# A change to a kernel

A Trainium2 kernel in raw Bass. Each change is traced through the code before it is run; then its result is given, and at the end why.

## The inputs

From the reference program:

~~~python
D_MODEL = 2048
BATCH = 1
SEQ = 256
DEPTH = 2
DIFF_HEADS = 8
DIFF_QK_DIM = 64
DIFF_V_DIM = 128
DIFF_WIDTH = DIFF_HEADS * DIFF_V_DIM
MLA_HEADS = 8
MLA_Q_RANK = 512
MLA_KV_RANK = 512
MLA_NOPE_DIM = 128
MLA_ROPE_DIM = 64
MLA_V_DIM = 128
MLA_WIDTH = MLA_HEADS * MLA_V_DIM
MIX_WIDTH = DIFF_WIDTH + MLA_WIDTH
IN_SIZES = (
    DIFF_HEADS * 2 * DIFF_QK_DIM,
    DIFF_HEADS * 2 * DIFF_QK_DIM,
    DIFF_WIDTH,
    DIFF_WIDTH,
    MLA_Q_RANK,
    MLA_KV_RANK,
    MLA_ROPE_DIM,
    MLA_WIDTH,
)
IN_WIDTH = sum(IN_SIZES)
ROPE_THETA = 10000.0
NUM_BUCKETS = 32
MAX_DISTANCE = 128
BLOCK_Q = 128
EPS = 1e-6
NEG_INF = -1e30
DEPTH_2 = 1
N_MEM = 256
D_MIX = D_MODEL
D_CONV = 3 * D_MIX // 8
D_POOL = 3 * D_MIX // 8
D_XATT = D_MIX // 4
CONV_HEAD_DIM = 128
CONV_HEADS = D_CONV // CONV_HEAD_DIM
CONV_WIDTH = 3
POOL_WINDOWS = (2, 4, 8, 16)
POOL_GROUPS = len(POOL_WINDOWS)
POOL_GROUP_DIM = D_POOL // POOL_GROUPS
XATT_HEADS = 4
XATT_HEAD_DIM = D_XATT // XATT_HEADS
def setup_inputs(seed=0):
    out = dict(first_inputs(seed))
    for name, value in second_inputs(seed + 1).items():
        if name != "x":
            out[name + "_2"] = value
    return out
def setup_inputs(seed=0):
    import zlib
    import numpy as np
    out = dict(_drawn_inputs(seed))
    spreads = {}
    factors = {'diff_subln_g': 5.209,
     'mla_q_norm_g': 8.0,
     'mla_kv_norm_g': 8.0,
     'g_mem_2': 8.0,
     'ffn_conv_b_2': 22.634,
     'pool_scale_2': 7.294,
     'g_ffn_2': 4.304}
    for name, (base, spread) in spreads.items():
        noise = np.random.default_rng([zlib.crc32(name.encode()), seed]).standard_normal(out[name].shape)
        drawn = base * np.exp(spread * noise) if base else spread * noise
        out[name] = __import__('jax').numpy.asarray(drawn.astype(out[name].dtype))
    for name, factor in factors.items():
        out[name] = (out[name] * factor).astype(out[name].dtype)
    return out
~~~

## The kernel

This version passes the check below. Parts that the changes do not touch are left out, as marked.

~~~python
import math
from contextlib import ExitStack
import numpy as np
import concourse.bass as bass
from concourse import mybir
from concourse.alu_op_type import AluOpType as ALU
F32 = mybir.dt.float32
F32R = mybir.dt.float32r
BF16 = mybir.dt.bfloat16
I32 = mybir.dt.int32
ACT = mybir.ActivationFunctionType
AX_X = mybir.AxisListType.X
P = 128
SEQ = 256
T = SEQ // P
D = 2048
KT = D // P
LAYERS = 2
# ... lines 19 to 47 left out
FT = D_FF // P
TAPS = 3
UNIT = 1024
RING = 4
LEAD = 3
U_MEM = 16
# ... lines 54 to 60 left out
G_NORM = 0
# ... lines 62 to 65 left out
G_POOL = G_KV + LAYERS * 4
# ... lines 67 to 80 stand in the diff
DIFF_TB = [2, 3, 4, 7, 8, 11, 12, 13]
# ... lines 82 to 133 left out
QKV_END = [max(j for j in QKV_ROWS if QKV[j][2] == c) for c in range(6)]
# ... lines 135 to 152 left out
N_PIECES = sum(len(pieces) for pieces in POOL_PIECES)
# ... lines 154 to 156 left out
    ident = np.eye(P, dtype=np.float32)
# ... lines 158 to 179 left out
def build(nc, dram, out):
    k_tiled = lambda w: w.rearrange("l (k p) n -> p (l k) n", p=P)
    w_in, w_uq, w_ukv, w_out = (k_tiled(dram[n]) for n in ("w_in", "w_uq", "w_ukv", "w_out"))
    w_kv2, w_in2, w_out2, w_up2, w_down2 = (
        k_tiled(dram[n]) for n in ("w_kv_2", "w_in_2", "w_out_2", "w_up_2", "w_down_2"))
    by_token = lambda a: a.rearrange("b (t p) d -> p (b t) d", p=P)
# ... lines 186 to 189 left out
    with ctx:
        def sb(name, shape, dt=F32, stack=ctx):
            return stack.enter_context(nc.sbuf_tensor("sb_" + name, shape, dt))
        def sem(name):
            return ctx.enter_context(nc.semaphore(name))
        ident = sb("ident", [P, P])
        par_ffn = sb("par_ffn", [P, TAPS + 1, FFN_ROWS])
        stage = sb("stage", [P, RING, UNIT])
        w_hi = sb("w_hi", [P, RING, UNIT], F32R)
        w_lo = sb("w_lo", [P, RING, UNIT], F32R)
# ... lines 200 to 205 left out
        xT = sb("xT", [P, KT, 2, SEQ], F32R)
        par = sb("par", [P, G_ALL])
        turn_f32 = sb("turn_f32", [P, 2, 512])
# ... lines 209 to 211 left out
        rstd = sb("rstd", [P, T])
        newton_v = sb("newton_v", [P, 16])
        newton_t = sb("newton_t", [P, 16])
        junk = sb("junk", [P, 512], BF16)
# ... lines 216 to 221 stand in the diff
        aux = ctx.enter_context(nc.psum_tensor("aux", [P, 4, 512], F32))
# ... lines 223 to 225 left out
        staged = [sem(f"staged{i}") for i in range(RING)]
        hi_ready = sem("hi_ready")
        lo_ready = sem("lo_ready")
        unit_used = sem("unit_used")
# ... lines 230 to 243 stand in the diff
        x_squared, c_squared, o_squared = sem("x_squared"), sem("c_squared"), sem("o_squared")
        c_rstd = sem("c_rstd")
        key_zeroed = sem("key_zeroed")
# ... lines 247 to 251 left out
        z_silu, gated = sem("z_silu"), sem("gated")
# ... lines 253 to 276 left out
        class Steps:
            def __init__(self, eng, semaphore, base=0):
                self.eng, self.semaphore, self.base, self.n = eng, semaphore, base, 0
            def __call__(self, ins):
                self.n += 1
                ins.then_inc(self.semaphore, 1)
                self.eng.wait_ge(self.semaphore, self.base + self.n)
        blocks4 = lambda ap: ap.rearrange("p (k t) -> p k t", k=4)
        blocks2 = lambda ap: ap.rearrange("p (k t) -> p k t", k=2)
        wide = lambda ap, n: ap.unsqueeze(2).broadcast_to([ap.shape[0], ap.shape[1], n])
        again = lambda ap, n: ap.unsqueeze(1).broadcast_to([ap.shape[0], n, ap.shape[1]])
        def token_part(tile_, c, t, h):
            return tile_[:, 4 * c:4 * c + 4, h, t * P:(t + 1) * P]
        def load(sp, base, j, src, n, last_in_slot=None):
# ... lines 291 to 295 left out
        def round_unit(act, quads, j, unstaged=0, size=UNIT):
            act.wait_ge(staged[j % RING], quads * 16 + (j // RING + 1 - unstaged) * 16)
            if not (isinstance(quads, int) and 4 * quads + j < RING):
                act.wait_ge(unit_used, quads * 4 + (j - RING + 1))
            act.activation(w_hi[:, j % RING, 0:size], stage[:, j % RING, 0:size], ACT.Copy).then_inc(hi_ready, 1)
        def rest_unit(dve, base, j, size=UNIT):
            dve.wait_ge(hi_ready, base + (j + 1))
            dve.tensor_tensor(w_lo[:, j % RING, 0:size], stage[:, j % RING, 0:size],
                              w_hi[:, j % RING, 0:size].bitcast(F32), ALU.subtract).then_inc(lo_ready, 1)
# ... lines 305 to 317 left out
        def product_rows(pe, base, j, lhs, k0, nk, n, pair, first, last, before_tile1=None):
# ... lines 319 to 370 left out
        def multiplied(eng, base, j):
            eng.wait_ge(unit_used, base + (j + 1))
        def evacuate_scaled(dve, base, j, pair, n, dst, scale):
            multiplied(dve, base, j)
            for t in range(T):
                ins = dve.tensor_scalar(dst(t), acc[:, 2 * pair + t, 0:n], scale[:, t:t + 1], None, ALU.mult)
            ins.then_inc(acc_free[pair], 1)
# ... lines 378 to 383 left out
        def turn(pe, use, src, bank=0, ahead=0):
            if not (isinstance(use, int) and use <= ahead):
                pe.wait_ge(tb_free, use - ahead)
            for i in range(4):
                mm = pe.transpose(aux[:, bank, i * P:(i + 1) * P], src(i), ident[:, :])
            mm.then_inc(tb_filled, 1)
        def x_block(c, t):
            return lambda i: x[:, t, (4 * c + i) * P:(4 * c + i + 1) * P]
        def turn_scale(dve, use, split, gains, slot=0, bank=0, blocks=blocks4):
            dve.wait_ge(tb_filled, use + 1)
            if not (isinstance(split, int) and split <= 0):
                dve.wait_ge(turn_lo, split)
            dve.tensor_tensor(blocks(turn_f32[:, slot, :]), blocks(aux[:, bank, :]), wide(gains, 512 // gains.shape[1]),
                              ALU.mult)\
               .then_inc(tb_free, 1)
        def turn_round(act, use, dst, slot=0, blocks=blocks4):
            act.wait_ge(tb_free, use + 1)
            act.activation(dst, blocks(turn_f32[:, slot, :]), ACT.Copy).then_inc(turn_hi, 1)
        def turn_rest(dve, turned, dst_hi, dst_lo, slot=0, blocks=blocks4):
            dve.wait_ge(turn_hi, turned + 1)
            dve.tensor_tensor(dst_lo, blocks(turn_f32[:, slot, :]), dst_hi.bitcast(F32), ALU.subtract)\
               .then_inc(turn_lo, 1)
# ... lines 406 to 412 left out
        def rsqrt(step, dve, y, s, n, mean_of, done=None):
            v, t = newton_v[:, 0:n], newton_t[:, 0:n]
            step(dve.tensor_scalar(v, s, 1.0 / mean_of, EPS, ALU.mult, ALU.add))
            step(dve.tensor_scalar(y.bitcast(I32), v.bitcast(I32), -0.5, 1597463007.0, ALU.mult, ALU.add))
            for i in range(3):
                step(dve.tensor_tensor(t, y, y, ALU.mult))
                step(dve.scalar_tensor_tensor(out=t, in0=t, scalar=-0.5, in1=v, op0=ALU.mult, op1=ALU.mult))
                last = dve.scalar_tensor_tensor(out=y, in0=t, scalar=1.5, in1=y, op0=ALU.add, op1=ALU.mult)
                if i == 2 and done is not None:
                    last.then_inc(done, 1)
                else:
                    step(last)
# ... lines 425 to 433 left out
        def x_rstd(step, dve, squares, done=None):
# ... lines 435 to 437 left out
        def square_x(step, act, c, tiles=range(T)):
            for t in tiles:
                step(act.activation(junk[:, :], x[:, t, c * 512:(c + 1) * 512], ACT.Square,
                                    accum_out=sumsq_x[:, t, c:c + 1]))
        mixing = ExitStack()
        mT = sb("mT", [P, KT, 2, SEQ], F32R, mixing)
# ... lines 444 to 446 left out
        b1 = lambda name, shape, dt=F32: sb(name, shape, dt, block1)
        qa = b1("qa", [P, T, WIDTH])
        kz = b1("kz", [P, T, 2 * WIDTH])
        qb = b1("qb", [P, T, UQ_WIDTH])
# ... lines 451 to 461 left out
        inv_sum = b1("inv_sum", [P, 4])
# ... lines 463 to 470 stand in the diff
        qkv_lo = mT[:, 4:8, :, :].rearrange("p k h t -> p (k h t)").rearrange("p (s n) -> p s n", n=UNIT)
# ... lines 472 to 477 left out
        q_tmp = kz[:, :, 512:640].rearrange("p a (h e) -> p a h e", e=ROPE // 2)
# ... lines 479 to 484 stand in the diff
        table = kvb[0:BUCKETS, 1, 1024:1032]
# ... lines 486 to 494 stand in the diff
        half2 = b2("half2", [P, 2, SEQ])
# ... lines 496 to 500 left out
        mkv = b2("mkv", [P, T, 2 * D_XATT])
# ... lines 502 to 643 left out
                dve.tensor_tensor(b21, b22, b21, ALU.add).then_inc(qkv_sums_ready, 1)
# ... lines 645 to 661 stand in the diff
                        return w[:, bass.ds(layer * tiles + nk * i, nk), c0 if not isinstance(c0, int)
                                 else slice(c0, c0 + n)]
# ... lines 664 to 669 left out
                    def load_qkv_pair(n):
# ... lines 671 to 676 left out
                        else:
                            sp.wait_ge(unit_used, base - 16)
                        for part, src in enumerate((crossed_in(layer, 2 * i, 2 * third, 1),
                                                    crossed_in(layer, 2 * i, 2 * third + 1, -1))):
                            sp.dma_start(qkv_pair(n)[:, part, :].rearrange("p (k n) -> p k n", n=512), src)\
# ... lines 682 to 687 stand in the diff
                            if first + 4 == j:
# ... lines 689 to 701 left out
                    for c in range(4):
                        for i in range(8):
                            load(sp, base, U_QKV + 32 + 8 * c + i,
                                 rows(w_in, KT, i, 2, (COL_ZA if c < 2 else COL_ZB) + (c % 2) * 512), 512)
# ... lines 706 to 711 stand in the diff
                for c in range(4):
# ... lines 713 to 742 left out
                for t, ready, count, cols in ((0, final_row, 2, slice(0, 2 * 512)), (0, final_last, 2, slice(2 * 512, D)),
                                              (1, final_row, 1, slice(0, 512)), (1, final_last, 1, slice(3 * 512, D)),
                                              (1, final_last, 2, slice(2 * 512, 3 * 512))):
                    sp.wait_ge(ready[t], count)
                    sp.dma_start(by_token(out)[:, t, cols], x[:, t, cols]).then_inc(stored, 16)
# ... lines 748 to 757 stand in the diff
                pool.dma_start(onehot, dram["c_onehot"]).then_inc(bias_loaded, 16)
                pool.dma_start(table, dram["rel_bias_table"]).then_inc(bias_loaded, 16)
                pool.dma_start(future, dram["c_future"]).then_inc(bias_loaded, 16)
# ... lines 761 to 766 stand in the diff
# ... lines 767 to 770 left out
# ... lines 771 to 777 stand in the diff
# ... lines 778 to 791 left out
                    for t in range(T):
# ... lines 793 to 803 left out
                        last = pool.tensor_tensor(dst[:, :, :, h2:ROPE], dst[:, :, :, h2:ROPE], q_tmp, ALU.add)
# ... lines 805 to 819 left out
                for i, (tile_, p0, n) in enumerate(sum(POOL_PIECES, [])):
                    pool.dma_start(pool_w[p0:p0 + n, i, :], w_rows[tile_ * P + p0:tile_ * P + p0 + n, :])\
                        .then_inc(mix_loaded, 16)
                pool.wait_ge(lo_ready, U4 + (SEVEN_FIRST[-2] + 4))
# ... lines 824 to 869 stand in the diff
                    tb0 = layer * TB_LAYER + TB_PRO
                    gain0 = layer * GAIN_LAYER + TURNS_PRO
# ... lines 872 to 958 left out
                    def qkv_seven(j):
# ... lines 960 to 967 left out
                        qkv_passes(acc[:, 0, :], near(1, 0), j + 1, 0).then_inc(unit_used, 1)
                        pe.wait_ge(lo_ready, base + (j + 3))
                        qkv_passes(m_fifth, mixed(0), j + 2, 0, first, last)
                        qkv_passes(m_seventh, mixed(3), j + 2, 1, first, last).then_inc(unit_used, 1)
# ... lines 972 to 997 stand in the diff
# ... lines 998 to 1125 left out
                for u in range(U_MIX):
# ... lines 1127 to 1134 left out
                    if u == 10:
# ... lines 1136 to 1141 stand in the diff
                        pool_matmul(POOL_OUT.index(u))
# ... lines 1143 to 1223 left out
                for t in range(T):
                    o = acc[:, 2 + t, :]
                    for j in range(DOWN_TAIL, U_DOWN):
# ... lines 1227 to 1229 left out
                        for k in range(2):
# ... lines 1231 to 1234 left out
                            mm = pe.matmul(o, a_lo, hi[:, k, :], start=False, stop=(i, k) == (FT // 2 - 1, 1))
# ... lines 1236 to 1268 stand in the diff
                    tb0 = layer * TB_LAYER + TB_PRO
# ... lines 1270 to 1340 left out
                    for u in range(U_QKV):
                        if u - 4 in QKV_LAST_SEVEN:
                            third = QKV_LAST_SEVEN.index(u - 4) + 1
                            multiplied(act, quads * 4, u - 1)
                            act.activation(qkv_part(2 * third, 0), m_first, ACT.Copy).then_inc(m_copied, 1)
                        for j in qkv_ahead(u):
                            if j < U_QKV:
# ... lines 1348 to 1357 stand in the diff
                    for u in range(32):
# ... lines 1359 to 1399 left out
                    for u in range(32):
# ... lines 1401 to 1404 left out
                        if c > 0 and i in (2, 3):
                            turn_round(act, tb0 + (X_TB + 2 * (c - 1) + i - 2), token_part(xT, c - 1, i - 2, 0))
# ... lines 1407 to 1412 stand in the diff
                    act.activation(half[:, :, :], acc[:, 2 * pair:2 * pair + 2, SEQ:2 * SEQ], ACT.Copy)\
# ... lines 1414 to 1438 left out
                for u in range(U_MIX):
# ... lines 1440 to 1443 left out
                    if 4 <= u < 8:
                        act.wait_ge(x_normed, u - 3)
                        square_x(x_step, act, u - 4)
# ... lines 1447 to 1452 stand in the diff
                        act.activation(mkT[:, 2 * g:2 * g + 2, :].rearrange("p h k -> p (h k)"), tb,
                                       ACT.Copy).then_inc(tb_free, 1)
# ... lines 1455 to 1530 left out
                act.dma_start(by_token(out)[:, 1, 512:2 * 512], x[:, 1, 512:2 * 512]).then_inc(stored, 16)
# ... lines 1532 to 1553 stand in the diff
                                           xT[:, 2 * i:2 * i + 2, 1, :].bitcast(F32), ALU.add))
# ... lines 1555 to 1559 left out
                    step(dve.tensor_tensor(fourth, a12, second, ALU.subtract))
# ... lines 1561 to 1590 stand in the diff
                        step(dve.tensor_tensor(par[:, G_MIX:G_MIX + KT], par[:, G_MIX:G_MIX + KT], par[:, G_FIN:G_ALL],
                                               ALU.mult))
                    if j == 6:
                        dve.wait_ge(bias_filled, 1)
                        dve.tensor_tensor(bias_e, acc[0:HEADS, 2, 0:SEQ + P], future, ALU.add).then_inc(bias_read, 1)
                        for l in range(LAYERS):
                            for i in range(2):
                                ins = dve.tensor_tensor_reduce(out=dot_tmp, in0=lam_raw[:, l, 2 * i, :],
                                                               in1=lam_raw[:, l, 2 * i + 1, :], scale=1.0, scalar=0.0,
                                                               op0=ALU.mult, op1=ALU.add,
                                                               accum_out=dots[:, 2 * l + i:2 * l + i + 1])
                                if (l, i) == (LAYERS - 1, 1):
# ... lines 1603 to 1615 stand in the diff
                            step(dve.tensor_tensor(neg_lam[:, l:l + 1], dots[:, 2 * l + 1:2 * l + 2],
# ... lines 1617 to 1623 stand in the diff
                    tb0 = layer * TB_LAYER + TB_PRO
                    gain0 = layer * GAIN_LAYER + TURNS_PRO
# ... lines 1626 to 1714 left out
                    for j in range(U_QKV):
# ... lines 1716 to 1724 left out
                        if j == 1:
                            step(dve.tensor_scalar(lam_l[:, 0:1], neg_lam[:, bass.ds(layer, 1)], 1.0, None, ALU.mult))
# ... lines 1727 to 1744 stand in the diff
# ... lines 1745 to 1775 left out
                    for u in range(32):
# ... lines 1777 to 1780 left out
                        if c > 0 and i in (2, 3):
                            k = 2 * (c - 1) + i - 2
                            turn_scale(dve, tb0 + (X_TB + k), gain0 + (6 + k),
# ... lines 1784 to 1789 stand in the diff
# ... lines 1790 to 1802 left out
                def conv_taps(y, u, tap, done=None):
# ... lines 1804 to 1807 left out
                    for d in (1, 2):
                        last = dve.scalar_tensor_tensor(out=y[:, d:SEQ], in0=u[:, 0:SEQ - d], scalar=tap[2 - d],
# ... lines 1810 to 2109 left out
def kernel(**arrays):
# ... lines 2111 to 2122 stand in the diff
    out = nc.dram_tensor("out", [1, SEQ, D], F32, kind="ExternalOutput")
# ... lines 2124 to 2127 left out
~~~

## The check

Each version is built for the chip and then run in the instruction-level simulator with its race detector on. The run must end, and the outputs must be finite and agree with the reference within bounds. A version can fail by a data race, a semaphore race, a deadlock, NaN or inf, wrong values, a read of memory that it has not written, or a refusal by the build. The simulator fills memory that was never written with NaN and refuses most reads of bytes that still belong to an earlier tile.

## Change 1, to the kernel above

~~~diff
--- before.py
+++ after.py
@@ -67,14 +67,13 @@
 G_CONV = G_POOL + CT
 G_MEM = G_CONV + TAPS * CT
 G_SUBLN = G_MEM + KT
-G_ROWS = G_SUBLN + LAYERS
-G_FIN = G_ROWS
+G_FIN = G_SUBLN + LAYERS
 G_ALL = G_FIN + KT
 FFN_ROWS = 2 * FT
-assert G_ROWS <= P and FFN_ROWS <= P
-TURNS_PRO = 2 * 8 - 2
-WARM = (12, 4)
+TURNS_PRO = -2
+WARM = 18
 TB_PRO = TURNS_PRO
+BY_PARTS = 3
 TB_LAYER = 38
 GAIN_LAYER = 12
 TURN_LAYER = 20
@@ -216,6 +215,8 @@
         sumsq_o = sb("sumsq_o", [P, HEADS * T])
         rstd_o = sb("rstd_o", [P, HEADS * T])
         sumsq_m = sb("sumsq_m", [P, T, 4])
+        sumsq_m2 = sb("sumsq_m2", [P, T])
+        rstd_m = sb("rstd_m", [P, T])
         gain_c = sb("gain_c", [P, 8])
         neg_lam = sb("neg_lam", [P, LAYERS])
         acc = ctx.enter_context(nc.psum_tensor("acc", [P, 4, 512], F32))
@@ -230,14 +231,18 @@
         acc_free = [sem("acc_free0"), sem("acc_free1")]
         tb_filled, tb_free = sem("tb_filled"), sem("tb_free")
         turn_hi, turn_lo = sem("turn_hi"), sem("turn_lo")
-        par_loaded, rows_loaded = sem("par_loaded"), sem("rows_loaded")
+        par_loaded, first_loaded, warm_ready = sem("par_loaded"), sem("first_loaded"), sem("warm_ready")
+        first_hi, first_lo = sem("first_hi"), sem("first_lo")
+        mem_hi, mem_lo, x_hi, x_lo = sem("mem_hi"), sem("mem_lo"), sem("x_hi"), sem("x_lo")
+        x_turned = [sem(f"x_turned{g}") for g in range(8)]
+        mem_rows = [sem(f"mem_rows{c}") for c in range(4)]
+        mkv_scaled = sem("mkv_scaled")
         x_loaded = [sem(f"x_loaded{c}") for c in range(4)]
         mem_loaded = [sem(f"mem_loaded{g}") for g in range(8)]
-        ident_loaded, bias_loaded, consts_loaded = sem("ident_loaded"), sem("bias_loaded"), sem("consts_loaded")
+        bias_loaded, consts_loaded = sem("bias_loaded"), sem("consts_loaded")
         bias_out, bias_back, kv_out = sem("bias_out"), sem("bias_back"), sem("kv_out")
         mix_loaded, gfin_loaded, stored = sem("mix_loaded"), sem("gfin_loaded"), sem("stored")
         gmid_loaded = sem("gmid_loaded")
-        par_filled, par_read = sem("par_filled"), sem("par_read")
         bias_filled, bias_read = sem("bias_filled"), sem("bias_read")
         dots_ready, exp_dots = sem("dots_ready"), sem("exp_dots")
         m_squared = sem("m_squared")
@@ -463,8 +468,6 @@
         mix_f = b1("mix_f", [P, 2])
         sumsq_c = b1("sumsq_c", [P, 4])
         rstd_c = b1("rstd_c", [P, 4])
-        sumsq_m2 = b1("sumsq_m2", [P, T])
-        rstd_m = b1("rstd_m", [P, T])
         dots = b1("dots", [P, 2 * LAYERS])
         seven_x = b1("seven_x", [P, QKV_MIXED, 2, 4 * P], F32R)
         qkv_hi = mT[:, 0:4, :, :].rearrange("p k h t -> p (k h t)").rearrange("p (s n) -> p s n", n=UNIT)
@@ -479,6 +482,8 @@
         key_sum = qb[:, 0, 2 * RANK:2 * RANK + SEQ]
         key_fold = qb[:, 1, 2 * RANK:2 * RANK + ROPE]
         mem = kz
+        raw_T = kz[:, :, :].rearrange("p a n -> p (a n)").rearrange("p (k t) -> p k t", t=SEQ)
+        warm = turn_f32[:, 0, 0:P]
         mem_kv1 = qa
         lam_raw = kvb[:, 1, 0:LAYERS * 4 * DQ].rearrange("p (l j d) -> p l j d", l=LAYERS, j=4)
         onehot = kvb[0:BUCKETS, 1, 640:1024]
@@ -486,9 +491,6 @@
         future = kvb[0:HEADS, 1, 1032:1416]
         bias_e = kvb[0:HEADS, 1, 1416:1800]
         dot_tmp = kvb[:, 1, 1800:1864]
-        par_rows = qb[0:G_ROWS, 0, 0:P]
-        ffn_rows = qb[0:FFN_ROWS, 0, P:P + (TAPS + 1) * P]
-        fin_rows = qb[0:KT, 0, (TAPS + 2) * P:(TAPS + 3) * P]
         block1.close()
         block2 = ExitStack()
         b2 = lambda name, shape, dt=F32: sb(name, shape, dt, block2)
@@ -645,17 +647,19 @@
         with nc.Block() as block:
             @block.sync
             def _(sp):
-                sp.dma_start(ident[:, :], dram["c_ident"]).then_inc(ident_loaded, 16)
-                sp.dma_start(par_rows, dram["par_rows"]).then_inc(par_loaded, 16)
-                for j in range(U_MEM):
+                sp.dma_start(stage[:, 0, 0:512], w_kv2[:, 0, 0:512]).then_inc(first_loaded, 16)
+                sp.dma_start(stage[:, 0, 512:UNIT], w_kv2[:, 1, 0:512]).then_inc(staged[0], 16)
+                for j in range(1, U_MEM):
                     c, k = j // 8, 2 * (j % 8)
                     if j < 8:
-                        cols = slice(j * 256, (j + 1) * 256)
-                        sp.dma_start(mem[:, :, cols], by_token(dram["mem_2"])[:, :, cols]).then_inc(mem_loaded[j], 16)
+                        sp.dma_start(raw_T[:, 2 * j:2 * j + 2, :], dram["mem_T"][:, 2 * j:2 * j + 2, :])\
+                          .then_inc(mem_loaded[j], 16)
                     load(sp, 0, j, w_kv2[:, k:k + 2, c * 512:(c + 1) * 512], 512)
-                    if 7 <= j < 11:
-                        cols = slice((j - 7) * 512, (j - 6) * 512)
-                        sp.dma_start(x[:, :, cols], by_token(dram["x"])[:, :, cols]).then_inc(x_loaded[j - 7], 16)
+                    if j >= 8:
+                        g = j - 8
+                        sp.wait_ge(mem_lo, 2 * g + 2)
+                        sp.dma_start(raw_T[:, 2 * g:2 * g + 2, :], dram["x_T"][:, 2 * g:2 * g + 2, :])\
+                          .then_inc(x_turned[g], 16)
                 for layer in range(LAYERS):
                     base = layer * U_LAYER + U_MEM
                     def rows(w, tiles, i, nk, c0, n=512):
@@ -682,6 +686,9 @@
                               .then_inc(qkv_pair_staged[n % 2], 16)
                     for r, j in enumerate(QKV_ROWS):
                         load_qkv_rows(r)
+                        if layer == 0 and 4 <= r < 8:
+                            cols = slice((r - 4) * 512, (r - 3) * 512)
+                            sp.dma_start(x[:, :, cols], by_token(dram["x"])[:, :, cols]).then_inc(x_loaded[r - 4], 16)
                         if r == 10:
                             load_qkv_pair(0)
                         for n, first in enumerate(QKV_SEVENS[:-1]):
@@ -706,6 +713,11 @@
                     for c in range(4):
                         for i in range(8):
                             load(sp, base, U_QKV + 64 + 8 * c + i, rows(w_out, KT, i, 2, c * 512), 512)
+                            if layer == 0 and c == 1 and i % 2 == 1:
+                                sp.wait_ge(gated, 8)
+                                cols = slice(i // 2 * 512, (i // 2 + 1) * 512)
+                                sp.dma_start(mem[:, :, cols], by_token(dram["mem_2"])[:, :, cols])\
+                                  .then_inc(mem_rows[i // 2], 16)
                 for n, tile_ in enumerate(MIX_TILES):
                     for i in range(4):
                         load(sp, U2, 4 * n + i, w_in2[:, 4 * i:4 * i + 4, tile_ * P:tile_ * P + 256], 256)
@@ -748,10 +760,9 @@
                 sp.wait_ge(stored, 96)
             @block.gpsimd
             def _(pool):
+                pool.memset(warm, 0.0).then_inc(warm_ready, 1)
+                pool.wait_ge(warm_ready, 1)
                 pool.wait_ge(staged[1], 16)
-                pool.dma_start(ffn_rows.rearrange("r (j p) -> r j p", p=P),
-                               dram["ffn_rows"].rearrange("j r p -> r j p")).then_inc(rows_loaded, 16)
-                pool.dma_start(fin_rows, dram["final_norm_g"].rearrange("(k p) -> k p", p=P)).then_inc(rows_loaded, 16)
                 pool.dma_start(kvb[:, 1, 0:LAYERS * 4 * DQ],
                                dram["diff_lambda"].rearrange("l j d -> (l j d)").partition_broadcast(P))\
                     .then_inc(bias_loaded, 16)
@@ -761,6 +772,8 @@
                 pool.dma_start(causal[:, :], dram["c_causal"]).then_inc(consts_loaded, 16)
                 pool.dma_start(rope[:, :, :], dram["c_rope"].rearrange("(t p) n -> p t n", p=P))\
                     .then_inc(consts_loaded, 16)
+                pool.dma_start(ident[:, :], dram["c_ident"]).then_inc(consts_loaded, 16)
+                pool.dma_start(par_ffn[:, :, :], dram["par_ffn"]).then_inc(consts_loaded, 16)
                 pool.memset(krz[ROPE:P, 0, :], 0.0).then_inc(key_zeroed, 1)
                 pool.memset(krz[0:ROPE, 1, :], 0.0).then_inc(key_zeroed, 1)
                 pool.wait_ge(key_zeroed, 2)
@@ -771,7 +784,7 @@
                 pool.wait_ge(acc_free[0], 1)
                 pool.wait_ge(acc_free[1], 1)
                 pool.dma_start(kv_dram, mem_kv1[:, :, :]).then_inc(kv_out, 16)
-                pool.wait_ge(consts_loaded, 32)
+                pool.wait_ge(consts_loaded, 64)
                 for layer in range(LAYERS):
                     pairs = layer * (C_LAYER // 2) + C_MEM // 2
                     step = Steps(pool, pool_step, layer * 19)
@@ -824,46 +837,54 @@
                 pool.dma_start(gfin[:, :], dram["g_final_2"].partition_broadcast(P)).then_inc(gfin_loaded, 16)
             @block.tensor
             def _(pe):
-                pe.wait_ge(ident_loaded, 16)
-                pe.wait_ge(par_loaded, 16)
-                pe.transpose(acc[:, 2, 0:G_ROWS], par_rows, ident[0:G_ROWS, 0:G_ROWS]).then_inc(par_filled, 1)
-                def turn_in(g):
-                    if g < 8:
-                        pe.wait_ge(mem_loaded[g], 16)
-                        turn(pe, g, lambda i: mem[:, i % 2, (2 * g + i // 2) * P:(2 * g + i // 2 + 1) * P], g % 4, 3)
-                    else:
-                        c = (g - 8) // 2
-                        pe.wait_ge(x_loaded[c], 16)
-                        turn(pe, g, x_block(c, g % 2), g % 4, 3)
-                for g in range(2):
-                    turn_in(g)
-                    for i in range(WARM[g]):
-                        pe.transpose(acc[:, 3, 0:P], ident[:, :], ident[:, :])
-                for j in range(U_MEM):
+                pe.wait_ge(warm_ready, 1)
+                for i in range(WARM):
+                    pe.matmul(acc[:, 3, 0:P], warm, warm, start=True, stop=True)
+                def first_product():
+                    hi, lo = (w[:, 0, :].rearrange("p (k n) -> p k n", n=512) for w in (w_hi, w_lo))
+                    for k in range(2):
+                        m_hi, m_lo = (lambda t, h=h: mT[:, k, h, t * P:(t + 1) * P] for h in range(2))
+                        pe.wait_ge(hi_ready if k else first_hi, 1)
+                        pe.wait_ge(mem_hi, k + 1)
+                        for t in range(T):
+                            pe.matmul(acc[:, t, :], m_hi(t), hi[:, k, :], start=k == 0, stop=False)
+                        pe.wait_ge(lo_ready if k else first_lo, 1)
+                        for t in range(T):
+                            pe.matmul(acc[:, t, :], m_hi(t), lo[:, k, :], start=False, stop=False)
+                        pe.wait_ge(mem_lo, k + 1)
+                        for t in range(T):
+                            mm = pe.matmul(acc[:, t, :], m_lo(t), hi[:, k, :], start=False, stop=False)
+                    mm.then_inc(unit_used, 1)
+                def product_by_parts(j):
+                    hi, lo = (w[:, j % RING, :].rearrange("p (k n) -> p k n", n=512) for w in (w_hi, w_lo))
+                    both = [(k, t) for k in range(2) for t in range(T)]
+                    m_part = lambda k, h, t: mT[:, 2 * j + k, h, t * P:(t + 1) * P]
+                    pe.wait_ge(hi_ready, j + 1)
+                    pe.wait_ge(mem_hi, 2 * j + 2)
+                    for k, t in both:
+                        pe.matmul(acc[:, t, :], m_part(k, 0, t), hi[:, k, :], start=False, stop=False)
+                    pe.wait_ge(mem_lo, 2 * j + 2)
+                    for k, t in both:
+                        pe.matmul(acc[:, t, :], m_part(k, 1, t), hi[:, k, :], start=False, stop=False)
+                    pe.wait_ge(lo_ready, j + 1)
+                    for k, t in both:
+                        mm = pe.matmul(acc[:, t, :], m_part(k, 0, t), lo[:, k, :], start=False, stop=False)
+                    mm.then_inc(unit_used, 1)
+                first_product()
+                for j in range(1, BY_PARTS):
+                    product_by_parts(j)
+                for j in range(BY_PARTS, U_MEM):
                     c, i = j // 8, j % 8
                     if c == 0:
-                        pe.wait_ge(turn_lo, i + 1)
+                        pe.wait_ge(mem_lo, 2 * i + 2)
                     if j == 8:
-                        pe.wait_ge(par_read, 2)
                         pe.wait_ge(bias_read, 1)
                     product_rows(pe, 0, j, mT, 2 * i, 2, 512, c, i == 0, i == 7)
-                    if j == 0:
-                        turn_in(2)
-                    if j < 5 or 6 <= j < 12:
-                        turn_in(3 + j if j < 5 else 2 + j)
-                    if j == 3:
-                        pe.wait_ge(rows_loaded, 32)
-                        pe.wait_ge(par_read, 1)
-                        pe.transpose(acc[:, 2, G_FIN:G_ALL], fin_rows, ident[0:KT, 0:KT])
-                        for i in range(TAPS + 1):
-                            mm = pe.transpose(acc[:, 3, i * P:i * P + FFN_ROWS], ffn_rows[:, i * P:(i + 1) * P],
-                                              ident[0:FFN_ROWS, 0:FFN_ROWS])
-                        mm.then_inc(par_filled, 1)
                     if j == 6:
                         pe.wait_ge(bias_loaded, 64)
-                        pe.wait_ge(par_read, 2)
                         pe.matmul(acc[0:HEADS, 2, 0:SEQ + P], table, onehot, start=True, stop=True)\
                           .then_inc(bias_filled, 1)
+                pe.wait_ge(consts_loaded, 64)
                 for layer in range(LAYERS):
                     base = layer * U_LAYER + U_MEM
                     pairs = layer * (C_LAYER // 2) + C_MEM // 2
@@ -972,26 +993,28 @@
                         pe.wait_ge(lo_ready, base + (j + 4))
                         qkv_passes(m_sixth, mixed(1), j + 3, 0, first, last)
                         qkv_passes(acc[:, 1, :], near(1, 1), j + 3, 1).then_inc(unit_used, 1)
-                    pe.wait_ge(turn_lo, gain0)
+                    if layer > 0:
+                        pe.wait_ge(turn_lo, gain0)
                     for u, (kind, i, c) in enumerate(QKV):
                         if kind == "rows":
                             if u == QKV_BEGIN[c]:
                                 banks_free(pe, pairs, c)
-                            if u in (0, 6):
+                            if layer == 0 and c == 0:
+                                pe.wait_ge(x_lo, 2 * i + 2)
+                            if layer > 0 and u in (0, 6):
                                 pe.wait_ge(turn_lo, gain0 + (2 if u else 0))
                             qkv_rows(u)
                         if kind == "seven0":
                             if u == QKV_FIRST_SEVEN[0]:
                                 pe.wait_ge(mixed_ready, QKV_MIXED * (layer + 1))
-                                pe.wait_ge(tb_free, tb0 + 2)
                                 if layer > 0:
+                                    pe.wait_ge(tb_free, tb0 + 2)
                                     pe.wait_ge(row_max, head0)
                                     pe.wait_ge(pv_free, pv0)
                             elif u in QKV_FIRST_SEVEN:
                                 pe.wait_ge(m_free, 2 * layer + 1)
                             qkv_seven(u)
-                        if u in (2, 3):
-                            pe.wait_ge(x_loaded[3], 16)
+                        if layer > 0 and u in (2, 3):
                             evacuated(pe, pairs, -1)
                             turn(pe, tb0 + (u - 2), x_block(3, u - 2))
                     for u in range(32):
@@ -1136,6 +1159,7 @@
                         spread_rstd(rb2, 1)
                     if u in (10, 11):
                         pe.wait_ge(mix_loaded, 16 * (2 + N_PIECES))
+                        pe.wait_ge(mkv_scaled, 1)
                         g = u - 10
                         turn(pe, TB2 + 2 + g, lambda i: mkv[:, i % 2, (2 * g + i // 2) * P:(2 * g + i // 2 + 1) * P])
                     if u in POOL_OUT:
@@ -1236,33 +1260,41 @@
                     mm.then_inc(last_product[t], 1)
             @block.scalar
             def _(act):
-                def turned_in(g):
-                    if g < 8:
-                        turn_round(act, g, mT[:, 2 * g:2 * g + 2, 0, :], g % 2, blocks2)
-                    else:
-                        turn_round(act, g, token_part(xT, (g - 8) // 2, g % 2, 0), g % 2)
-                round_unit(act, 0, 0)
-                turned_in(0)
-                turned_in(1)
+                act.dma_start(par[:, :], dram["par"]).then_inc(par_loaded, 16)
+                act.dma_start(raw_T[:, 0:2, :], dram["mem_T"][:, 0:2, :]).then_inc(mem_loaded[0], 16)
+                def round_raw(g, dst, first_gain, loaded, done):
+                    act.wait_ge(loaded[g], 16)
+                    for k in range(2 * g, 2 * g + 2):
+                        act.activation(dst[:, k, 0, :], raw_T[:, k, :], ACT.Copy,
+                                       scale=par[:, first_gain + k:first_gain + k + 1]).then_inc(done, 1)
+                def round_mem(g):
+                    round_raw(g, mT, G_MEM, mem_loaded, mem_hi)
+                act.wait_ge(first_loaded, 16)
+                act.activation(w_hi[:, 0, 0:512], stage[:, 0, 0:512], ACT.Copy).then_inc(first_hi, 1)
+                act.wait_ge(par_loaded, 16)
+                round_mem(0)
+                act.wait_ge(staged[0], 16)
+                act.activation(w_hi[:, 0, 512:UNIT], stage[:, 0, 512:UNIT], ACT.Copy).then_inc(hi_ready, 1)
+                round_mem(1)
                 round_unit(act, 0, 1)
+                round_mem(2)
                 round_unit(act, 0, 2)
                 m_step = Steps(act, m_squared)
-                x_step = Steps(act, x_squared)
                 for j in range(U_MEM):
+                    if j < 5:
+                        round_mem(3 + j)
                     round_unit(act, 0, j + LEAD)
-                    if j < 6:
-                        turned_in(2 + j)
-                    if 8 <= j < 14:
-                        turned_in(j)
-                    if 2 <= j < 10:
-                        c, t = (j - 2) // 2, j % 2
-                        m_step(act.activation(junk[:, :], mem[:, t, c * 512:(c + 1) * 512], ACT.Square,
-                                              accum_out=sumsq_m[:, t, c:c + 1]))
+                    if j >= 8:
+                        round_raw(j - 8, xT, G_NORM, x_turned, x_hi)
                     if j == 7:
                         act.wait_ge(dots_ready, 1)
                         act.activation(dots[:, :], dots[:, :], ACT.Exp).then_inc(exp_dots, 1)
-                    if 10 <= j < 16:
-                        square_x(x_step, act, (j - 10) // 2, ((j - 10) % 2,))
+                    if j == 10:
+                        multiplied(act, 0, 7)
+                        for t in range(T):
+                            ins = act.activation(mem_kv1[:, t, 0:512], acc[:, t, :], ACT.Copy)
+                        ins.then_inc(acc_free[0], 1)
+                x_first = Steps(act, x_squared)
                 for layer in range(LAYERS):
                     quads = layer * (U_LAYER // RING) + U_MEM // RING
                     pairs = layer * (C_LAYER // 2) + C_MEM // 2
@@ -1348,10 +1380,19 @@
                                 round_qkv(act, layer, j)
                             else:
                                 rounded(j - LEAD)
-                        if u == 1:
+                        if layer == 0 and u == 1:
+                            multiplied(act, 0, U_MEM - 1)
+                            for t in range(T):
+                                ins = act.activation(mem_kv1[:, t, 512:1024], acc[:, 2 + t, :], ACT.Copy)
+                            ins.then_inc(acc_free[1], 1)
+                        if layer == 0 and 5 <= u < 13:
+                            c, t = divmod(u - 5, 2)
+                            act.wait_ge(x_loaded[c], 16)
+                            square_x(x_first, act, c, (t,))
+                        if layer > 0 and u == 1:
                             evacuated(act, pairs, -1)
                             square_x(Steps(act, x_squared, layer * SQ_PRO + 6), act, 3)
-                        if u in (2, 3):
+                        if layer > 0 and u in (2, 3):
                             turn_round(act, tb0 + (u - 2), token_part(xT, 3, u - 2, 0))
                         if u - 2 in QKV_END[2:]:
                             scale_qkv(QKV_END.index(u - 2))
@@ -1407,6 +1448,11 @@
                         if c > 0 and i == 1:
                             evacuated(act, pairs, 20 + c - 1)
                             square_x(x_step, act, c - 1)
+                        if layer == 0 and c > 0 and 4 <= i < 7 and 3 * (c - 1) + i - 4 < 8:
+                            part, t = divmod(3 * (c - 1) + i - 4, 2)
+                            act.wait_ge(mem_rows[part], 16)
+                            m_step(act.activation(junk[:, :], mem[:, t, part * 512:(part + 1) * 512], ACT.Square,
+                                                  accum_out=sumsq_m[:, t, part:part + 1]))
                 def copy_half(half, base, j, pair, pairs_now, c):
                     multiplied(act, base, j)
                     evacuated(act, pairs_now, c - 1)
@@ -1447,6 +1493,11 @@
                     n, i = u // 4, u % 4
                     if u in (0, 1):
                         turn_round(act, TB2 + u, token_part(xT, 3, u, 0))
+                    if u == 9:
+                        act.wait_ge(mix_loaded, 16 * (2 + N_PIECES))
+                        for t in range(T):
+                            ins = act.activation(mkv[:, t, :], mkv[:, t, :], ACT.Copy, scale=rstd_m[:, t:t + 1])
+                        ins.then_inc(mkv_scaled, 1)
                     if u in (10, 11):
                         g = u - 10
                         act.wait_ge(tb_filled, TB2 + 3 + g)
@@ -1532,22 +1583,21 @@
             @block.vector
             def _(dve):
                 step = Steps(dve, dve_step)
-                dve.wait_ge(par_filled, 1)
-                dve.tensor_copy(par[:, 0:G_ROWS], acc[:, 2, 0:G_ROWS]).then_inc(par_read, 1)
-                dve.wait_ge(par_read, 1)
-                def scale_in(g):
-                    if g < 8:
-                        k = G_MEM + 2 * g
-                        turn_scale(dve, g, g - 1, par[:, k:k + 2], g % 2, g % 4, blocks2)
-                    else:
-                        k = G_NORM + 4 * ((g - 8) // 2)
-                        turn_scale(dve, g, g - 1, par[:, k:k + 4], g % 2, g % 4)
-                def rest_in(g):
-                    if g < 8:
-                        turn_rest(dve, g, mT[:, 2 * g:2 * g + 2, 0, :], mT[:, 2 * g:2 * g + 2, 1, :], g % 2, blocks2)
-                    else:
-                        c, t = (g - 8) // 2, g % 2
-                        turn_rest(dve, g, token_part(xT, c, t, 0), token_part(xT, c, t, 1), g % 2)
+                dve.wait_ge(par_loaded, 16)
+                def rest_raw(g, dst, first_gain, rounded, done):
+                    for k in range(2 * g, 2 * g + 2):
+                        dve.wait_ge(rounded, k + 1)
+                        dve.scalar_tensor_tensor(out=dst[:, k, 1, :], in0=raw_T[:, k, :],
+                                                 scalar=par[:, first_gain + k:first_gain + k + 1],
+                                                 in1=dst[:, k, 0, :].bitcast(F32), op0=ALU.mult, op1=ALU.subtract)\
+                           .then_inc(done, 1)
+                def rest_mem(g):
+                    rest_raw(g, mT, G_MEM, mem_hi, mem_lo)
+                def rest_first(k):
+                    cols = slice(k * 512, (k + 1) * 512)
+                    dve.wait_ge(hi_ready if k else first_hi, 1)
+                    dve.tensor_tensor(w_lo[:, 0, cols], stage[:, 0, cols], w_hi[:, 0, cols].bitcast(F32), ALU.subtract)\
+                       .then_inc(lo_ready if k else first_lo, 1)
                 def mix_x(i):
                     step(dve.tensor_tensor(mix_whole.rearrange("p (k t) -> p k t", k=2),
                                            xT[:, 2 * i:2 * i + 2, 0, :].bitcast(F32),
@@ -1561,30 +1611,20 @@
                     step(dve.tensor_scalar(seven_x[:, i, 0, :], mix_four, 1.0, None, ALU.mult))
                     dve.tensor_tensor(seven_x[:, i, 1, :], mix_four, seven_x[:, i, 0, :].bitcast(F32), ALU.subtract)\
                        .then_inc(mixed_ready, 1)
-                scale_in(0)
-                rest_unit(dve, 0, 0)
-                rest_in(0)
-                scale_in(1)
-                rest_in(1)
+                rest_first(0)
+                rest_mem(0)
+                rest_first(1)
+                rest_mem(1)
                 rest_unit(dve, 0, 1)
+                rest_mem(2)
                 rest_unit(dve, 0, 2)
                 for j in range(U_MEM):
-                    if j < 6:
-                        scale_in(2 + j)
+                    if j < 5:
+                        rest_mem(3 + j)
                     rest_unit(dve, 0, j + LEAD)
-                    if j < 6:
-                        rest_in(2 + j)
-                    if 7 <= j < 13:
-                        scale_in(1 + j)
-                    if 8 <= j < 14:
-                        rest_in(j)
+                    if j >= 8:
+                        rest_raw(j - 8, xT, G_NORM, x_hi, x_lo)
                     if j == 4:
-                        dve.wait_ge(par_filled, 2)
-                        dve.tensor_copy(par[:, G_FIN:G_ALL], acc[:, 2, G_FIN:G_ALL])
-                        dve.tensor_copy(par_ffn[:, :, :],
-                                        acc[:, 3, :].rearrange("p (j r) -> p j r", r=P)[:, :, 0:FFN_ROWS])\
-                           .then_inc(par_read, 1)
-                        dve.wait_ge(par_read, 2)
                         for l in range(LAYERS):
                             g = par[:, G_SUBLN + l:G_SUBLN + l + 1]
                             step(dve.tensor_scalar(g, g, 1.0 - lam_init(l), None, ALU.mult))
@@ -1603,13 +1643,6 @@
                                     ins.then_inc(dots_ready, 1)
                                 else:
                                     step(ins)
-                    if j == 10:
-                        dve.wait_ge(m_squared, 8)
-                        step(dve.tensor_reduce(sumsq_m2[:, :], sumsq_m[:, :, :], AX_X, ALU.add))
-                        rsqrt(step, dve, rstd_m[:, :], sumsq_m2[:, :], T, D)
-                    if j in (11, 15):
-                        c = j // 13
-                        evacuate_scaled(dve, 0, 8 * c + 7, c, 512, lambda t: mem_kv1[:, t, c * 512:(c + 1) * 512], rstd_m)
                     if j == 8:
                         dve.wait_ge(exp_dots, 1)
                         for l in range(LAYERS):
@@ -1617,7 +1650,7 @@
                                                    dots[:, 2 * l:2 * l + 1], ALU.subtract))
                             step(dve.tensor_scalar(neg_lam[:, l:l + 1], neg_lam[:, l:l + 1], -lam_init(l), None,
                                                    ALU.add))
-                dve.wait_ge(consts_loaded, 32)
+                dve.wait_ge(consts_loaded, 64)
                 for layer in range(LAYERS):
                     base = layer * U_LAYER + U_MEM
                     pairs = layer * (C_LAYER // 2) + C_MEM // 2
@@ -1727,18 +1760,19 @@
                             step(dve.tensor_scalar(subln_l[:, :], par[:, bass.ds(layer + G_SUBLN, 1)], 1.0, None, ALU.mult))
                             step(dve.tensor_scalar(gain_c[:, 0:4], par[:, bass.ds(layer * 4 + G_Q, 4)], 1.0, None, ALU.mult))
                             step(dve.tensor_scalar(gain_c[:, 4:8], par[:, bass.ds(layer * 4 + G_KV, 4)], 1.0, None, ALU.mult))
-                        if j in (2, 3):
+                        if layer > 0 and j in (2, 3):
                             turn_scale(dve, tb0 + (j - 2), gain0 + (j - 2), par[:, bass.ds(layer * KT + 12, 4)])
                             turn_rest(dve, turn0 + (j - 2), token_part(xT, 3, j - 2, 0), token_part(xT, 3, j - 2, 1))
-                        if j == 4:
+                        if j == (4 if layer else 13):
                             x_rstd(step, dve, layer * SQ_PRO + SQ_PRO)
                         if j in (5, 9):
                             mix_x(j // 8)
-                        if j in QKV_END[0:2]:
-                            if j == QKV_END[0]:
-                                dve.wait_ge(kv_out, 16)
-                            c = QKV_END.index(j)
-                            evacuate_scaled(dve, base, j, c, 512, lambda t: qa[:, t, c * 512:(c + 1) * 512], rstd)
+                        for c, at in enumerate((QKV_END[0] if layer else 14, QKV_END[1])):
+                            if j == at:
+                                if c == 0:
+                                    dve.wait_ge(kv_out, 16)
+                                evacuate_scaled(dve, base, QKV_END[c], c, 512,
+                                                lambda t: qa[:, t, c * 512:(c + 1) * 512], rstd)
                     add_rows_qkv(5)
                     dve.wait_ge(bias_back, 16)
                     for u in range(32):
@@ -1784,6 +1818,10 @@
                                        par[:, bass.ds(layer * KT + (KT + 4 * (c - 1)), 4)])
                             turn_rest(dve, turn0 + (14 + k), token_part(xT, c - 1, i - 2, 0),
                                       token_part(xT, c - 1, i - 2, 1))
+                        if layer == 0 and u == 30:
+                            dve.wait_ge(m_squared, 8)
+                            step(dve.tensor_reduce(sumsq_m2[:, :], sumsq_m[:, :, :], AX_X, ALU.add))
+                            rsqrt(step, dve, rstd_m[:, :], sumsq_m2[:, :], T, D)
                         if i == 7:
                             add_to_x(dve, base, U_QKV + 64 + u, c % 2, c)
                 def spread(rb, squares, also=None):
@@ -2111,12 +2149,17 @@
     import concourse.bacc as _bacc
     from concourse.bass_utils import run_bass_kernel_spmd
     rows = lambda name: np.asarray(arrays[name]).reshape(-1, P)
+    channels_first = lambda name: np.ascontiguousarray(
+        np.asarray(arrays[name]).reshape(SEQ, KT, P).transpose(2, 1, 0))
     data = {n: np.asarray(arrays[n]) for n in (
         "x", "w_in", "diff_lambda", "rel_bias_table", "w_uq", "w_ukv", "w_out", "final_norm_g",
         "mem_2", "w_in_2", "pool_w_2", "w_kv_2", "w_out_2", "w_up_2", "w_down_2", "g_final_2")}
-    data["par_rows"] = np.concatenate([rows(n) for n in (
-        "norm_g", "g_mix_2", "g_ffn_2", "mla_q_norm_g", "mla_kv_norm_g", "pool_scale_2", "conv_w_2", "g_mem_2", "diff_subln_g")])
-    data["ffn_rows"] = np.concatenate([rows("ffn_conv_w_2"), rows("ffn_conv_b_2")]).reshape(TAPS + 1, FFN_ROWS, P)
+    data["par"] = np.ascontiguousarray(np.concatenate([rows(n) for n in (
+        "norm_g", "g_mix_2", "g_ffn_2", "mla_q_norm_g", "mla_kv_norm_g", "pool_scale_2", "conv_w_2", "g_mem_2",
+        "diff_subln_g", "final_norm_g")]).T)
+    data["par_ffn"] = np.ascontiguousarray(
+        np.concatenate([rows("ffn_conv_w_2"), rows("ffn_conv_b_2")]).reshape(TAPS + 1, FFN_ROWS, P).transpose(2, 0, 1))
+    data["mem_T"], data["x_T"] = channels_first("mem_2"), channels_first("x")
     data.update(shape_constants())
     nc = _bacc.Bacc("TRN2", target_bir_lowering=False, num_devices=1, dynamic_dma_scratch_size=2048)
     dram = {n: nc.dram_tensor(n, list(a.shape), F32, kind="ExternalInput").ap() for n, a in data.items()}
~~~

### Trace

1. The hunks, in order.
- Constants: `G_FIN = G_SUBLN + LAYERS`, `TURNS_PRO = -2`, `WARM = 18`, `BY_PARTS = 3`.
- Buffers: `sumsq_m2` and `rstd_m` move from block1 to `ctx`; `raw_T` is a view of `kz`; `warm` lies in `turn_f32`; the row staging areas in `qb` go.
- Semaphores: the `par_filled` group goes; `first_*`, `mem_hi/lo`, `x_hi/lo`, `x_turned`, `mem_rows` and `mkv_scaled` come.
- sync: unit 0 is split; `mem_T` then `x_T` go through `raw_T`; `x` loads at rows 4 to 7; `mem_2` reloads into `kz` after `gated` 8.
- gpsimd: a memset of `warm`; `ident` and `par_ffn` are loaded, and the count becomes 64.
- tensor: warm matmuls; `first_product` and `product_by_parts`; transposes leave the prologue.
- scalar: `round_raw`; unscaled evacuation of `mem_kv1`; later squares; `mkv` scaled at u == 9.
- vector: `rest_raw`; `x_rstd` at 13 and the c = 0 evacuation at 14 in layer 0; `rstd_m` at u == 30.
- host: `par`, `par_ffn`, `mem_T`, `x_T`.

2. Host shapes. The `par` rows are 32+16+16+8+8+6+18+16+2+16 = 138, transposed to [128, 138]. The order puts `final_norm_g` last, at `G_FIN`. `par_ffn` goes (4, rows, 128) to (128, 4, rows), as its tile. `channels_first` gives [128, 16, 256]. `raw_T` is 2 × 2048 = 4096 = 16 × 256 elements. These agree.

3. Unit 0. Does half a unit break the counts? The first half signals `first_loaded`, the second gives `staged[0]` 16. Unit 4 in slot 0 then waits 32 and gets it. ScalarE raises `first_hi`, then `hi_ready` to 1; VectorE raises `first_lo`, then `lo_ready` to 1. `rest_unit(1)` waits `hi_ready` 2 and `product_by_parts(1)` waits 2. `unit_used` becomes 1 after k = 1. One increment per unit holds.

4. PSUM flags. `start=k == 0` opens banks 0 and 1 separately, one per t. Later units pass False until i == 7; BY_PARTS = 3 makes `product_rows` start at i = 3 with first False. Warm matmuls end in bank 3 with start and stop, and unit 8 reopens bank 3. Bias uses bank 2 at j == 6, and `pe.wait_ge(bias_read, 1)` precedes unit 8. TensorE writes land in issue order, so the banks are clean.

5. Does `x_T` overwrite `raw_T` too soon? For g = 0 sync waits `mem_lo` 2; for g = 7 it waits 16. Each `mem_lo` increment follows VectorE's `dve.wait_ge(rounded, k + 1)`, so ScalarE's read is finished too. Final `mem_lo` is 16, from `rest_mem(0..7)`, the last at j = 4. Closed for both readers.

6. Prologue progress. ScalarE at j = 8 rounds unit 11, needing `unit_used` 8, which PE reaches after unit 7. PE's unit 8 waits `bias_read`, raised at VectorE j == 6 after PE's j == 6 bias matmul. `round_raw(0)` needs `x_turned[0]`, issued after load 8. At j = 13 ScalarE rounds unit 16, which sync loads after its g = 7 wait of `mem_lo` 16, already met. `dots_ready` comes from VectorE j = 6, `exp_dots` from ScalarE j = 7, awaited at VectorE j = 8. There is no circle.

7. The first evacuations. ScalarE at j == 10 waits `unit_used` 8 and raises `acc_free[0]` to 1; at layer 0 u == 1 it waits 16 and raises `acc_free[1]` to 1. Before that, rounding unit 20 needs PE to finish unit 15, in pair 1. Reads of banks 2 and 3 meet PE in banks 0 and 1. gpsimd then stores `mem_kv1`, and the `qa` overwrite waits `kv_out` 16.

8. Negative counters. `tb0` is -2 in layer 0, so the uses at +0 and +1 would be invalid; both `turn` sides are guarded by `layer > 0`, and so are `turn_scale`, `turn_rest` and `turn_round`. Layer 0's first use is tb0+2 = 0. It makes 36 of 38 uses, and layer 1 begins at 38-2 = 36. `turn_lo` gains 10 and layer 1 waits 12-2 = 10; `turn_hi` gains 18 = 20-2. The counts line up. The `turn_lo` waits dropped in layer 0 are replaced by `x_lo`; `tb_free` guarded `aux`, which now has no earlier user.

9. Does VectorE's `mix_x` read its own `xT` writes with no wait? The Trainium skill's VectorE page says a same-engine read after write is not safe by program order. No `x_lo` wait stands on VectorE. At j = 5 it has run `rest_qkv` for a unit near 24, behind `hi_ready`, behind `unit_used`, and PE had awaited `lo_ready` for units from 19 on, issued after `rest_raw(7)` on VectorE. Unit 20's use therefore follows all of `rest_raw`, provided VectorE completes in order, and that page calls it strict FIFO through a drain. The chain orders it.

10. `rstd` is later. ScalarE squares x at u = 5 to 12, eight steps on `x_squared`; sync issues x at rows 4 to 7 with no wait on those. `x_rstd` at 13 waits 8. The c = 0 evacuation follows at 14, raising `acc_free[0]` to 2. ScalarE's `scale_qkv(2)` uses products that needed that count, so its `rstd` is ready. Could PE stop on c = 2 before VectorE reaches 14? VectorE 14 needs unit 19 rounded, hence about 14 units multiplied. The QKV order is left out; it must put c = 2 after that. QKV_END[1] is likewise unseen.

11. `kz` reuse. Layer 0 key writes follow PE products behind the `lo_ready` chain of step 9, so `raw_T` is dead. The `mem_2` reload waits `gated` 8 after load 73. Is 8 the layer's full count, and does anything read `kz` afterwards? The gating lines are left out. Load 73 comes late, with early w_out units already rounded, so most of the attention is past.

12. `mem_rows` squares. Index 3(c-1)+i-4 runs 0..2, 3..5, 6..7, the last at u = 29. `m_squared` reaches 8, awaited by VectorE at u == 30. Parts 0 to 3 load at c = 1, i = 1, 3, 5, 7; ScalarE wants part 0 at u = 12. No cycle.

13. `mkv`. Scaling by token after the product equals scaling before it. `rstd_m` is in `ctx`, so block2 does not cover it. PE waits `mkv_scaled` before its turn at u = 10. Readers of the value half are unseen; the printed ones are guarded.

14. Constants. Four loads give `consts_loaded` 64, awaited by tensor, vector and gpsimd; `ident` is first read after that wait. `warm` has its own wait, and the first layer write to `turn_f32` follows `m_copied`. Operands of `rest_raw` are SBUF tensors with a per-partition scalar, a form the Trainium skill's VectorE page allows.

15. Weighing: no printed line yields a fault. The riskiest access is the `mem_2` reload into `kz`, which `sp.wait_ge(gated, 8)` closes if 8 is the layer's count; the 13/14 shift is second. A pass is forecast, with a data race as the chief alternative.

Verdict before the run: it passes the check (chance of passing: 77 in 100).

### Result

The version passed the check. It also gave the right result on a Trainium2 chip.

## Why change 1 passed

A near version failed with a data race:

~~~text
RaceCondition: Serialization hazard (Pool instruction with Q7 core 4 writing SBUF partitions 64-79 then Pool instruction with Q7 core 0 writing SBUF partitions 64-79): the earlier instruction is Pool instruction #5 and engine Pool is only synchronized with Pool instructions through #4 when the current instruction issues; two Q7 cores both reading, or both writing, the same 16 SBUF partitions at the same time can corrupt data and hang the Pool engine (seen on trn2 hardware). Make the Pool engine wait for the earlier instruction's completion before it issues the current one.
Earlier instruction:
[cut]
~~~

From that version to this one:

~~~diff
--- before.py
+++ after.py
@@ -762,4 +762,5 @@
             def _(pool):
                 pool.memset(warm, 0.0).then_inc(warm_ready, 1)
+                pool.wait_ge(warm_ready, 1)
                 pool.wait_ge(staged[1], 16)
                 pool.dma_start(kvb[:, 1, 0:LAYERS * 4 * DQ],
~~~

The easiest place to break is the new first instruction on Pool. `warm = turn_f32[:, 0, 0:P]` spans 128 partitions, so `pool.memset(warm, 0.0)` has Q7 core 4 write partitions 64-79.

The next printed Pool compute instruction is `pool.memset(krz[ROPE:P, 0, :], 0.0)`. `MLA_ROPE_DIM` is 64, so it starts at partition 64. Cores are counted from the operand's start partition, so there core 0 writes 64-79. The bytes differ, but two cores write the same 16 partitions.

The near version's message names exactly this: core 4 then core 0 on 64-79, with Pool synchronized only through #4. The end of the message is cut, but the one line that differs waits only for the `warm` memset, so that is the earlier instruction, #5; the later one, with core 0 on 64-79, is the `krz` memset that starts at partition 64.

The only differing line, `pool.wait_ge(warm_ready, 1)`, makes Pool wait for the memset's own completion increment. `pool.wait_ge(staged[1], 16)` waits on a sync DMA and `pe.wait_ge(warm_ready, 1)` holds TensorE, so neither orders Pool with itself.

The rule comes from the message. The Trainium skill's GPSIMD page agrees that consecutive Pool instructions are not a barrier between cores. The two `krz` memsets cover 64 to 127 and 0 to 63, so they share no partitions.

The trace in hindsight. The outcome was right, but the decisive spot was passed over: step 14 says "`warm` has its own wait" without asking which engine needs it, and no step compares the two Pool memsets.

Step 9 is false in "that page calls it strict FIFO through a drain": the VectorE page warns that the drain does not make a same-engine read after write safe; strict FIFO stands on the PSUM and TensorE pages. Step 11's "load 73" is unit `U_QKV` + 73, from 64 + 8 + 1.

Steps 7, 9, 10 and 11 lean on left-out lines (`qkv_ahead`, QKV order, gating). The pass settles in the simulator the doubts over the `kz` reload and the shift to 13 and 14; the chip run adds one right result.

To carry over. When a change adds a Pool compute instruction, compare its start partition with that of the next Pool compute instruction: if different Q7 cores fall on the same 16 partitions, look for a wait by Pool on the earlier one's own completion, even where the bytes differ.
